# A change to a kernel

A Trainium2 kernel in Tile. Each change is traced through the code before it is run; then its result is given, and at the end why.

## The inputs

From the reference program:

~~~python
D_MODEL = 1024
BATCH = 1
SEQ = 256
DEPTH = 2
CHUNK = 64
N_A_LAYERS = DEPTH // 2
N_B_LAYERS = DEPTH - N_A_LAYERS
A_HEADS = 8
A_HEAD_K = 128
A_HEAD_V = 128
A_QK_WIDTH = A_HEADS * A_HEAD_K
A_V_WIDTH = A_HEADS * A_HEAD_V
A_CONV = 4
A_CONV_WIDTH = 2 * A_QK_WIDTH + A_V_WIDTH
A_IN_WIDTH = 2 * A_QK_WIDTH + 2 * A_V_WIDTH + 2 * A_HEADS
B_HEADS = 16
B_HEAD_DIM = 64
B_WIDTH = B_HEADS * B_HEAD_DIM
LEFT_CHUNKS = 8
BAND = (LEFT_CHUNKS + 1) * CHUNK
REL_CLIP = 256
FFN_DIM = 2816
FFN_CONV = 3
EPS = 1e-6
NEG_INF = -1e30
DEPTH_2 = 1
CTX_LEN = 256
GRID_W = 64
RET_HEADS = 4
RET_DK = 128
RET_DV = 128
RET_CHUNK = 128
RET_W = RET_HEADS * RET_DV
RET_SCALE = RET_DK ** -0.5
ATT_HEADS = 8
ATT_KV_HEADS = 2
ATT_GROUP = ATT_HEADS // ATT_KV_HEADS
ATT_HD = 64
ATT_W = ATT_HEADS * ATT_HD
ATT_SCALE = ATT_HD ** -0.5
Q_BLOCK = 128
MIX_W = RET_W + ATT_W
D_FF = 4 * D_MODEL
ROPE_BASE = 10000.0
RQ_OFF = 0
RK_OFF = RQ_OFF + RET_HEADS * RET_DK
RG_OFF = RV_OFF + RET_W
def setup_inputs(seed=0):
    out = dict(first_inputs(seed))
    for name, value in second_inputs(seed + 1).items():
        if name != "x":
            out[name + "_2"] = value
    return out
def setup_inputs(seed=0):
    import zlib
    import numpy as np
    out = dict(_drawn_inputs(seed))
    spreads = {}
    factors = {'a_out_norm': 4.377,
     'kv_norm': 8.0,
     'b_norm': 8.0,
     'b_rel_bias': 4.945,
     'f_norm': 2.922,
     'f_conv_b': 5.925,
     'final_norm': 2.784,
     'norm1_g_2': 8.0,
     'norm2_g_2': 8.0,
     'ret_gn_g_2': 8.0,
     'q_norm_g_2': 8.0,
     'k_norm_g_2': 8.0,
     'final_norm_g_2': 2.738}
    for name, (base, spread) in spreads.items():
        noise = np.random.default_rng([zlib.crc32(name.encode()), seed]).standard_normal(out[name].shape)
        drawn = base * np.exp(spread * noise) if base else spread * noise
        out[name] = jnp.asarray(drawn.astype(out[name].dtype))
    for name, factor in factors.items():
        out[name] = (out[name] * factor).astype(out[name].dtype)
    return out
~~~

## The kernel

This version passes the check below. Parts that the changes do not touch are left out, as marked.

~~~python
from contextlib import ExitStack, contextmanager
import numpy as np
import concourse.bass as bass
import concourse.tile as tile
from concourse import bacc, mybir
from concourse._compat import with_exitstack
from concourse.bass_utils import run_bass_kernel_spmd
F32 = mybir.dt.float32
F32R = mybir.dt.float32r
AF = mybir.ActivationFunctionType
ALU = mybir.AluOpType
AX = mybir.AxisListType
PSUM = bass.MemoryType.PSUM
S = 256
D = 1024
KD = 8
FF = 2816
KF = 22
FF2 = 4096
EPS = 1e-6
GAINS = ["a_norm", "f_norm0", "f_norm1", "kv_norm", "b_norm", "final_norm",
         "norm1", "norm2", "final2"]
COLS = {}
# ... lines 24 to 30 left out
NPAR = _off
CMAT = ["tri", "suf", "maskM", "maskA"] + [f"lo{1 << i}" for i in range(7)]
def const_mats():
    r = np.arange(128)
    i, j = r[:, None], r[None, :]
    m = {}
    m["tri"] = (i <= j).astype(np.float32)
    m["suf"] = (i > j).astype(np.float32)
    m["maskM"] = np.where(i > j, 0.0, 1e30).astype(np.float32)
    m["maskA"] = np.where(j >= i, 0.0, -1e30).astype(np.float32)
    for e in range(7):
        s = 1 << e
        m[f"lo{s}"] = ((j // s % 2 == 0) & (i // s == j // s + 1)).astype(np.float32)
    return np.ascontiguousarray(np.concatenate([m[n] for n in CMAT], axis=1))
def rope_consts():
# ... lines 46 to 51 left out
    col = np.tile(np.arange(64, dtype=f32), 4)
# ... lines 53 to 59 left out
def dist_consts():
    j = np.arange(256)[:, None]
    i = np.arange(256)[None, :]
    m = [np.maximum(i - j, 0), np.maximum(j - i, 0), i + 256 - j, 256 - i + j]
    a = np.stack(m).astype(np.float32)
    return np.ascontiguousarray(a.reshape(4, 2, 128, 256).transpose(2, 0, 1, 3))
def units(w, c):
    k, n = w.shape
    return np.ascontiguousarray(
        w.reshape(k // 128, 128, n // c, c).transpose(2, 1, 0, 3)).reshape(n // c, 128, k // 128 * c)
def prep(x, a_norm, a_w_in, a_conv, a_A_log, a_dt_bias, a_out_norm, a_w_out, kv_norm, w_kv, b_norm,
         b_w_q, b_rel_bias, b_w_out, f_norm, f_w_up, f_conv, f_conv_b, f_w_down, final_norm, c_2,
         ctx_2, c_ctx_2, w_mod_2, b_mod_2, norm1_g_2, norm2_g_2, w_in_2, w_out_2, ret_log_rate_2,
         ret_gn_g_2, q_norm_g_2, k_norm_g_2, w_ff1_2, w_ff2_2, final_norm_g_2):
    def col(v):
        v = np.asarray(v)
        return v.reshape(-1, 128).T
    def bc(v):
        return np.broadcast_to(np.asarray(v).reshape(1, -1), (128, np.asarray(v).size))
    def t8(v):
        return np.ascontiguousarray(v.reshape(S, KD, 128).transpose(2, 1, 0))
# ... lines 81 to 84 left out
    ba_sgn[0:8] = -1.0
    parts = [col(a_norm[0]), col(f_norm[0]), col(f_norm[1]), col(kv_norm), col(b_norm[0]),
             col(final_norm), col(norm1_g_2[0]), col(norm2_g_2[0]), col(final_norm_g_2),
             col(a_conv[0]), col(f_conv[0]), col(f_conv[1]), col(f_conv_b[0]), col(f_conv_b[1]),
# ... lines 89 to 122 left out
    d["w_mod"] = np.ascontiguousarray(w_mod_2[0].T).reshape(48, 128, D)
    d["cb"] = np.ascontiguousarray(bc(c_2[0]))
    d["ccb"] = np.ascontiguousarray(bc(c_ctx_2))
    w = w_in_2[0]
# ... lines 127 to 138 left out
def tile_kernel(ctx: ExitStack, tc: tile.TileContext, I: dict, out: bass.AP, dbg=None, stop=None):
    nc = tc.nc
    dbg = dbg or {}
    V, A, T, G = nc.vector, nc.scalar, nc.tensor, nc.gpsimd
# ... lines 143 to 145 left out
    def after(i, j):
        tc.add_manual_dep(i.ins, j.ins.name, mybir.DependencyInfo(
            mybir.DependencyClass.NoSync, mybir.DependencyReason.DATA), reason="order")
    def act(out, in_, func, **kw):
        def chain(i):
            if state["last"] is not None:
                tc.add_manual_dep(i.ins, state["last"].name, mybir.DependencyInfo(
                    mybir.DependencyClass.NoSync, mybir.DependencyReason.DATA), reason="table sets")
            state["last"] = i.ins
        name = tables.get(func)
        if name and name != state["set"]:
            chain(A.preload_act_table_set(name))
            state["set"] = name
        i = A.activation(out, in_, func, **kw)
        if name:
            chain(i)
        return i
    def dump(name, ap):
        if name in dbg:
            nc.sync.dma_start(out=dbg[name], in_=ap)
    cst = ctx.enter_context(tc.tile_pool(name="cst", bufs=1))
    rawp = ctx.enter_context(tc.tile_pool(name="rawp", bufs=3))
    hip = ctx.enter_context(tc.tile_pool(name="hip", bufs=3))
    lop = ctx.enter_context(tc.tile_pool(name="lop", bufs=3))
    hp = ctx.enter_context(tc.tile_pool(name="hp", bufs=1))
    tp = ctx.enter_context(tc.tile_pool(name="tp", bufs=2))
    cur = {}
    @contextmanager
    def psum(name, mm, **roles):
        with tc.tile_pool(name=name, bufs=1, space=PSUM) as p:
            before = {k: cur.get(k) for k in ("p", "mm", "roles")}
            cur.update(p=p, mm=mm, roles=roles)
            yield
            cur.update(before)
    def axp(shape, name="ax"):
        for tag, (bufs, names) in cur["roles"].items():
            if name in names:
                return cur["p"].tile(shape, F32, name=name, tag=tag, bufs=bufs)
        raise KeyError(name)
    def mmp(name="mm"):
        return cur["p"].tile([128, 2, S], F32, name=name, tag="mm", bufs=cur["mm"])
    par = cst.tile([128, NPAR], F32, name="par", tag="par")
    nc.sync.dma_start(out=par, in_=I["par"])
    h = hp.tile([128, KD, S], F32, name="h", tag="h")
    for p in range(4):
        nc.sync.dma_start(out=h[:, 2 * p:2 * p + 2, :], in_=I["xT"][:, 2 * p:2 * p + 2, :])
    def pc(name, i=0, n=1):
        o = COLS[name][0] + i
        return par[:, o:o + n]
    def gain(name, k):
        return pc("gains", GAINS.index(name) * 8 + k)
    ones = cst.tile([128, 128], F32, name="ones", tag="ones")
    G.memset(ones, 1.0)
    epst = cst.tile([128, 1], F32, name="epst", tag="epst")
    G.memset(epst, EPS)
    modp = ctx.enter_context(tc.tile_pool(name="modp", bufs=1))
    mod = modp.tile([128, 48], F32, name="mod", tag="mod")
    modc = modp.tile([128, 16], F32, name="modc", tag="modc")
    ident = modp.tile([128, 128], F32, name="ident", tag="ident")
    nc.sync.dma_start(out=ident, in_=I["ident"])
    mcp = modp.tile([128, 2, 16], F32, name="mcp", tag="mcp")
    def bc_mid(ap, n):
        return ap.unsqueeze(1).to_broadcast([ap.shape[0], n, ap.shape[1]])
    def wload(src, kt, c, parts=1):
        raw = rawp.tile([128, kt, c], F32, name="raw", tag="raw")
        hi = hip.tile([128, kt, c], F32R, name="whi", tag="whi")
        lo = lop.tile([128, kt, c], F32R, name="wlo", tag="wlo")
        for i in range(parts):
            ks = slice(i * kt // parts, (i + 1) * kt // parts)
            cur["wdma"] = nc.sync.dma_start(out=raw[:, ks], in_=src.rearrange("p (k c) -> p k c", k=kt)[:, ks])
            A.copy(hi[:, ks], raw[:, ks])
            V.tensor_tensor(out=lo[:, ks], in0=raw[:, ks], in1=hi[:, ks], op=ALU.subtract)
        return hi, lo
    def mm3(ps, lh, ll, rh, rl, first, last):
        T.matmul(ps, lh, rh, start=first, stop=False)
        T.matmul(ps, lh, rl, start=False, stop=False)
        T.matmul(ps, ll, rh, start=False, stop=last)
    def proj_T(w, x, kt=KD, c=256):
        (wh, wl), (xh, xl) = w, x
        ps = mmp()
        for j in range(c // 128):
            for k in range(kt):
                cs = slice(j * 128, j * 128 + 128)
                mm3(ps[:, j, :], wh[:, k, cs], wl[:, k, cs], xh[:, k, :], xl[:, k, :],
                    k == 0, k == kt - 1)
        return ps
    def proj_N(w, x):
        (wh, wl), (xh, xl) = w, x
        ps = mmp()
        for t in range(2):
            ts = slice(t * 128, t * 128 + 128)
            for k in range(KD):
                T.matmul(ps[:, t, :], xh[:, k, ts], wh[:, k, :], start=k == 0, stop=False)
                T.matmul(ps[:, t, :], xh[:, k, ts], wl[:, k, :], start=False, stop=False)
                T.matmul(ps[:, t, :], xl[:, k, ts], wh[:, k, :], start=False, stop=k == KD - 1)
        return ps
    def sumsq_add(acc, src_pair, first):
        sq = tp.tile([128, 2, S], F32, name="sq", tag="sq")
        if first:
            act(acc, src_pair, AF.Square)
        else:
            act(sq, src_pair, AF.Square)
            V.tensor_tensor(out=acc, in0=acc, in1=sq, op=ALU.add)
    def rstd_of(ps, n, shape, tag="rstd", bufs=1):
        y = tp.tile(shape, F32, name="ry", tag="ry" + tag, bufs=bufs)
        act(y, ps, AF.Ln, bias=epst, scale=1.0 / n)
        act(y, y, AF.Exp, scale=-0.5)
        t = tp.tile(shape, F32, name="rt", tag="rt" + tag, bufs=bufs)
        act(t, y, AF.Square)
        V.scalar_tensor_tensor(out=t, in0=ps, scalar=n * EPS, in1=t, op0=ALU.add, op1=ALU.mult)
        V.tensor_scalar(out=t, in0=t, scalar1=-0.5 / n, scalar2=1.5, op0=ALU.mult, op1=ALU.add)
        V.tensor_tensor(out=t, in0=t, in1=y, op=ALU.mult)
        return t
    def rstd_fin(acc):
        ps = axp([128, S])
        T.matmul(ps, ones, acc[:, 0, :], start=True, stop=False)
        T.matmul(ps, ones, acc[:, 1, :], start=False, stop=True)
        return rstd_of(ps, D, [128, S])
    def sumsq(src):
        acc = tp.tile([128, 2, S], F32, name="acc", tag="acc", bufs=1)
        for p in range(4):
            sumsq_add(acc, src[:, 2 * p:2 * p + 2, :], p == 0)
        return acc
    xgp = ctx.enter_context(tc.tile_pool(name="xgp", bufs=1))
    def xg_tiles():
        return (xgp.tile([128, KD, S], F32R, name="xgh", tag="xgh"),
                xgp.tile([128, KD, S], F32R, name="xgl", tag="xgl"))
    def split_gain(xg, src, gname, u):
        for k in (2 * u, 2 * u + 1):
            act(xg[0][:, k, :], src[:, k, :], AF.Identity, scale=gain(gname, k))
            V.scalar_tensor_tensor(out=xg[1][:, k, :], in0=src[:, k, :], scalar=gain(gname, k),
                                   in1=xg[0][:, k, :], op0=ALU.mult, op1=ALU.subtract)
    def times_rstd(ps, rstd):
        u = tp.tile([128, 2, S], F32, name="un", tag="xn")
        V.tensor_tensor(out=u, in0=ps, in1=bc_mid(rstd, 2), op=ALU.mult)
        return u
    def split_mod(pool, src, rstd, gm, sh, names=("xh", "xl")):
        xh, xl = (pool.tile([128, KD, S], F32R, name=n, tag=n, bufs=1) for n in names)
        for k in range(KD):
            xn = tp.tile([128, S], F32, name="xm", tag="xn")
            V.scalar_tensor_tensor(out=xn, in0=src[:, k, :], scalar=gm[:, k:k + 1], in1=rstd,
                                   op0=ALU.mult, op1=ALU.mult)
            act(xh[:, k, :], xn, AF.Identity, bias=sh[:, k:k + 1])
            V.scalar_tensor_tensor(out=xl[:, k, :], in0=xn, scalar=sh[:, k:k + 1], in1=xh[:, k, :],
                                   op0=ALU.add, op1=ALU.subtract)
        return xh, xl
    def split_norm(pool, src, rstd, gname, sfx=""):
        xh = pool.tile([128, KD, S], F32R, name="xh", tag="xh" + sfx, bufs=1)
        xl = pool.tile([128, KD, S], F32R, name="xl", tag="xl" + sfx, bufs=1)
        for p in range(4):
            xn = tp.tile([128, 2, S], F32, name="xn", tag="xn")
# ... lines 297 to 304 left out
    def residual(h, u, ps, gate):
        hs = h[:, 2 * u:2 * u + 2, :]
        if gate is None and ps[0] is ps[1]:
            V.tensor_tensor(out=hs, in0=hs, in1=ps[0], op=ALU.add)
        else:
            for j in range(2):
                k = 2 * u + j
                V.scalar_tensor_tensor(out=h[:, k, :], in0=ps[j][:, j, :],
                                       scalar=1.0 if gate is None else gate[:, k:k + 1],
                                       in1=h[:, k, :], op0=ALU.mult, op1=ALU.add)
    def out_residual(wname, x, h, gate=None, nxt=None):
        xg = xg_tiles() if nxt else None
        acc = tp.tile([128, 2, S], F32, name="acc", tag="acc", bufs=1)
        for u in range(4):
            ps = proj_T(wload(I[wname][u], KD, 256), x)
            residual(h, u, [ps] * 2, gate)
            if nxt:
                split_gain(xg, h, nxt, u)
            sumsq_add(acc, h[:, 2 * u:2 * u + 2, :], u == 0)
        return h, acc, xg
    def delta(h):
        with psum("psd", 3, a=(1, ("ax", "rp", "kk", "kp", "kq", "vp", "ss")), z=(2, ("zp", "up", "sp", "wp")),
                  p=(2, ("pp", "xp", "vn", "op"))), \
                tc.tile_pool(name="ph0", bufs=1) as ph, tc.tile_pool(name="ph0b", bufs=2) as pb:
            cm = ph.tile([128, len(CMAT), 128], F32, name="cm", tag="cm")
            nc.sync.dma_start(out=cm, in_=I["cm"].rearrange("p (n c) -> p n c", c=128))
            wba = ph.tile([128, KD, 16], F32, name="wba", tag="P00")
            nc.sync.dma_start(out=wba, in_=I["w_ba"].rearrange("p (k c) -> p k c", k=KD))
            M = {n: cm[:, i, :] for i, n in enumerate(CMAT)}
            epsq = ph.tile([128, 1], F32, name="epsq", tag="epsq")
            G.memset(epsq, EPS * EPS * 128)
            xg = xg_tiles()
            for u in range(4):
                split_gain(xg, h, "a_norm", u)
            w0 = wload(I["w_a"][0], KD, 256, parts=4)
            rstd = rstd_fin(sumsq(h))
            wbh = ph.tile([128, KD, 16], F32R, name="wbh", tag="P01")
            wbl = ph.tile([128, KD, 16], F32R, name="wbl", tag="P10")
# ... lines 343 to 345 left out
            for k in range(KD):
                mm3(ps, wbh[:, k, :], wbl[:, k, :], xg[0][:, k, :], xg[1][:, k, :], k == 0, k == KD - 1)
            bar = ph.tile([16, S], F32, name="bar", tag="P11")
            V.tensor_tensor(out=bar, in0=ps, in1=rstd[0:16, :], op=ALU.mult)
            act(bar, bar, AF.Identity, bias=pc("ba_bias")[0:16, :], scale=pc("ba_sgn")[0:16, :])
            ps = axp([128, 2, 16])
            for c in range(2):
                T.transpose(ps[:, c, :], bar[:, c * 128:c * 128 + 128], ident[0:16, 0:16])
            sm = [128, 2, 16]
            zt = ph.tile(sm, F32, name="zt", tag="zt")
            V.tensor_copy(zt, ps)
            e = ph.tile(sm, F32, name="spe", tag="spe")
            u1 = ph.tile(sm, F32, name="spu", tag="spu")
            cr = ph.tile(sm, F32, name="spc", tag="spc")
# ... lines 360 to 369 left out
            beta = ph.tile([128, 2, 8], F32, name="beta", tag="beta")
            act(beta, e[:, :, 0:8], AF.Exp, scale=-1.0)
            al = ph.tile([128, 8], F32, name="al", tag="al")
            act(al, pc("A_log", 0, 8), AF.Exp)
            g = ph.tile([128, 2, 8], F32, name="g", tag="g")
# ... lines 375 to 383 left out
            gc = ph.tile([128, 2, 8], F32, name="gc", tag="gc")
            V.tensor_copy(gc, ps[:, :, 0:8])
            esuf = ph.tile([128, 8], F32, name="esuf", tag="esuf")
            act(esuf, ps[:, 0, 8:16], AF.Exp)
            nbe = ph.tile([128, 8], F32, name="nbe", tag="nbe")
# ... lines 389 to 394 left out
            gcr = ph.tile([8, S], F32, name="gcr", tag="X00")
            V.tensor_copy(gcr, ps)
            def conv4(ps, j0):
                y = pb.tile([128, 2, S], F32, name="cv", tag="cv")
                for j in range(2):
                    ch = j0 + j
                    act(y[:, j, :], ps[:, j, :], AF.Identity, scale=pc("a_conv", 72 + ch))
                    for s in range(1, 4):
                        V.scalar_tensor_tensor(out=y[:, j, s:], in0=ps[:, j, :S - s],
                                               scalar=pc("a_conv", (3 - s) * 24 + ch),
                                               in1=y[:, j, s:], op0=ALU.mult, op1=ALU.add)
                return y
            kT = ph.tile([128, 8, S], F32, name="kT", tag="kT")
            qT = ph.tile([128, 8, S], F32, name="qT", tag="qT")
            kv4 = [128, 4, 128]
            ke0 = ph.tile([128, 8, 128], F32, name="ke0", tag="ke0")
            kb1 = ph.tile([128, 8, 128], F32, name="kb1", tag="kb1")
            bv = ph.tile([128, 2, 8, 128], F32, name="bv", tag="bv")
            Mt, Pt, at = {}, {}, {}
            er = ph.tile([128, 8, 128], F32, name="er", tag="er")
            def grp(ap, c, hg):
                return ap[:, hg * 4:hg * 4 + 4, c * 128:c * 128 + 128]
            for hg in range(2):
                for c in range(2):
# ... lines 419 to 422 left out
                    a = ph.tile(kv4, F32, name="at", tag=f"at{c}{hg}")
                    m = ph.tile(kv4, F32, name="M", tag=f"M{c}{hg}")
# ... lines 425 to 431 left out
                    if c == 1:
                        act(er[:, hg * 4:hg * 4 + 4, :], rp, AF.Exp)
                    at[c, hg], Mt[c, hg] = a, m
            x = split_norm(ph, h, rstd, "a_norm")
            for u in range(4):
                w = wload(I["w_a"][u], KD, 256) if u else w0
                un = times_rstd(proj_T(w, xg), rstd)
                act(kT[:, 2 * u:2 * u + 2, :], conv4(un, 8 + 2 * u), AF.Silu)
            for u in range(4):
                ks = kT[:, 2 * u:2 * u + 2, :]
                sq = tp.tile([128, 2, S], F32, name="ksq", tag="sq")
                act(sq, ks, AF.Square)
                ps2 = axp([128, 2, S], "zp" if u % 2 else "pp")
                T.matmul(ps2, ones, sq, start=True, stop=True)
                r = tp.tile([128, 2, S], F32, name="kr", tag="xn")
# ... lines 447 to 462 left out
            for hg in range(2):
                for c in range(2):
# ... lines 465 to 467 left out
                    for hh in range(4):
                        hd = hg * 4 + hh
                        if c == 0:
                            act(ke0[:, hd, :], kp[:, hh, :], AF.Identity, scale=esuf[:, hd:hd + 1])
                        else:
                            act(kb1[:, hd, :], kp[:, hh, :], AF.Identity, scale=nbe[:, hd:hd + 1])
            mbuf = [xgp.tile([128, 4, 4, 128], F32, name="mbuf", tag=t) for t in ("xgh", "xgl")]
            nm = 0
            Xt = {}
            for key in Mt:
                X = ph.tile(kv4, F32, name="X", tag=f"X{key[0]}{key[1]}")
                V.tensor_tensor(out=X, in0=Mt[key], in1=bc_mid(M["lo1"], 4), op=ALU.mult)
                V.tensor_tensor(out=X, in0=bc_mid(ident, 4), in1=X, op=ALU.subtract)
                P = ph.tile(kv4, F32, name="P", tag=f"P{key[0]}{key[1]}")
                V.transpose(out=P, in_=X)
                Xt[key], Pt[key] = X, P
            for s in (2, 4, 8, 16, 32, 64):
                for key in Mt:
# ... lines 486 to 492 left out
                    z = tp.tile(kv4, F32, name="Z", tag="xn")
# ... lines 494 to 499 left out
                    if s < 64:
                        Xn = X
                        if s < 32:
                            V.transpose(out=Xn, in_=Pn)
                        else:
                            xp = axp(kv4, "xp")
                            for hh in range(4):
# ... lines 507 to 514 left out
            for hg in range(2):
                for c in range(2):
                    kq = axp(kv4, "kq")
                    for hh in range(4):
                        cs = slice(c * 128, c * 128 + 128)
                        T.matmul(kq[:, hh, :], kT[:, hg * 4 + hh, cs], qT[:, hg * 4 + hh, cs],
                                 start=True, stop=True)
                    V.tensor_tensor(out=at[c, hg], in0=kq, in1=at[c, hg], op=ALU.mult)
                V.tensor_tensor(out=er[:, hg * 4:hg * 4 + 4, :], in0=er[:, hg * 4:hg * 4 + 4, :],
                                in1=grp(qT, 1, hg), op=ALU.mult)
            for u in range(4):
# ... lines 526 to 533 left out
                for j in range(2):
                    for c in range(2):
                        hd = 2 * u + j
                        act(bv[:, c, hd, :], vp[:, c, j, :], AF.Identity,
                                     scale=beta[:, c, hd:hd + 1])
            for hg in range(2):
                H = [hg * 4 + hh for hh in range(4)]
# ... lines 541 to 543 left out
                u0 = ph.tile(kv4, F32, name="u0", tag=f"X0{hg}")
# ... lines 545 to 548 left out
                s1 = ph.tile(kv4, F32, name="s1", tag=f"X1{hg}")
# ... lines 550 to 553 left out
                wt = ph.tile(kv4, F32, name="wt", tag=f"M0{hg}")
# ... lines 555 to 559 left out
                vn = ph.tile(kv4, F32, name="vn", tag=f"M1{hg}")
                A.copy(vn, vp)
                for c in range(2):
                    op = axp(kv4, "op")
                    for hh in range(4):
                        if c == 0:
                            T.matmul(op[:, hh, :], u0[:, hh, :], at[0, hg][:, hh, :], start=True, stop=True)
                        else:
                            T.matmul(op[:, hh, :], s1[:, hh, :], er[:, H[hh], :], start=True, stop=False)
                            T.matmul(op[:, hh, :], vn[:, hh, :], at[1, hg][:, hh, :], start=False, stop=True)
                    act(at[c, hg], op, AF.Copy)
            zs = ph.tile([128, 8, S], F32, name="zs", tag="kT")
            def gates(u):
                ps = proj_T(wload(I["w_a"][12 + u], KD, 256), x)
                act(zs[:, 2 * u:2 * u + 2, :], ps, AF.Silu)
            gates(0)
            gates(1)
            for hg in range(2):
                for c in range(2):
                    o = at[c, hg]
                    qs = tp.tile(kv4, F32, name="qsq", tag="sq")
                    act(qs, grp(qT, c, hg), AF.Square, scale=EPS ** 0.5 * 128)
                    sq = tp.tile(kv4, F32, name="osq", tag="sq")
                    act(sq, o, AF.Square)
                    ss = axp(kv4, "sp" if c else "op")
                    T.matmul(ss, ones, sq, start=True, stop=False)
                    T.matmul(ss, ones, qs, start=False, stop=True)
                    r = tp.tile(kv4, F32, name="orr", tag="xn")
# ... lines 588 to 592 left out
            yh = ph.tile([128, KD, S], F32R, name="yh", tag="xh")
            yl = ph.tile([128, KD, S], F32R, name="yl", tag="xl")
            for hg in range(2):
                for c in range(2):
                    r = at[c, hg]
                    V.scalar_tensor_tensor(out=r, in0=r, scalar=pc("a_on"), in1=grp(zs, c, hg),
                                           op0=ALU.mult, op1=ALU.mult)
# ... lines 600 to 604 left out
    def conv_ffn(h, acc, xg, l, nxt, also, also_up):
        with psum(f"psf{l}", 6, a=(1, ("ax",))), \
                tc.tile_pool(name=f"pf{l}", bufs=1) as ph, tc.tile_pool(name=f"pf{l}b", bufs=2) as pb:
            rstd = rstd_fin(acc)
            x = split_norm(ph, h, rstd, f"f_norm{l}")
            hh_ = ph.tile([128, KF, S], F32R, name="hidh", tag="hidh")
            hl_ = ph.tile([128, KF, S], F32R, name="hidl", tag="hidl")
            for c in range(KF):
                ps = proj_T(wload(I[f"w_up{l}"][c], KD, 256), xg if c < 3 else x)
                if c < 3:
                    ps = times_rstd(ps, rstd)
                y = pb.tile([128, 2, S], F32, name="fy", tag="fy")
                for j in range(2):
                    ch = j * KF + c
                    act(y[:, j, :], ps[:, j, :], AF.Identity, scale=pc(f"f_conv{l}", 88 + ch),
                                 bias=pc(f"f_b{l}", ch))
                    for s in range(1, 3):
                        V.scalar_tensor_tensor(out=y[:, j, s:], in0=ps[:, j, :S - s],
                                               scalar=pc(f"f_conv{l}", (2 - s) * 44 + ch),
                                               in1=y[:, j, s:], op0=ALU.mult, op1=ALU.add)
                sg = pb.tile([128, S], F32, name="fsg", tag="fsg")
                act(sg, y[:, 0, :], AF.Silu)
                E = V
                E.tensor_tensor(out=sg, in0=sg, in1=y[:, 1, :], op=ALU.mult)
                cur["at"] = A.copy(hh_[:, c, :], sg)
                E.tensor_tensor(out=hl_[:, c, :], in0=sg, in1=hh_[:, c, :], op=ALU.subtract)
                also_up(c)
            return down(f"w_dn{l}", 11, (hh_, hl_), h, nxt=nxt, also=also and (lambda i: also(ph, i)))
    def down(wname, kt, x, h, gate=None, nxt=None, also=None):
        xg = xg_tiles() if nxt else None
        acc = tp.tile([128, 2, S], F32, name="acc", tag="acc", bufs=1)
        xh, xl = x
        for u in range(4):
            pj = [mmp()] * 2 if u else [mmp(), mmp()]
            for i in range(4):
                j, b = (i // 2, i % 2) if u else (i % 2, i // 2)
                wh, wl = wload(I[wname][2 * (2 * u + j) + b], kt, 128)
                if also:
# ... lines 643 to 649 left out
            if nxt:
                split_gain(xg, h, nxt, u)
            sumsq_add(acc, h[:, 2 * u:2 * u + 2, :], u == 0)
        return h, acc, xg
    def chunk_attention(h, acc, xg):
        with psum("psa", 3, s=(2, ("sp",)), p=(2, ("pp",)), o=(1, ("op", "ax"))), \
                tc.tile_pool(name="pa", bufs=1) as ph, tc.tile_pool(name="pab", bufs=2) as pb:
            rstd = rstd_fin(acc)
            rcol = ph.tile([128, 2], F32, name="rcol", tag="rcol")
            rps = axp([128, 2])
            for t in range(2):
                T.matmul(rps[:, t:t + 1], rstd[0:1, 128 * t:128 * t + 128], ones[0:1, 0:1],
                         start=True, stop=True)
            V.tensor_copy(rcol, rps)
            xq = split_norm(ph, h, rstd, "b_norm", "q")
            kT = ph.tile([128, 8, S], F32, name="kT1", tag="kT1")
            qT = ph.tile([128, 8, S], F32, name="qT1", tag="qT1")
            vt = ph.tile([128, 2, D], F32, name="vt", tag="vt")
            oh = ph.tile([128, KD, S], F32R, name="oh", tag="oh")
            ol = ph.tile([128, KD, S], F32R, name="ol", tag="ol")
            def project_k(u):
                ps = proj_T(wload(I["w_k"][u], KD, 256), xg)
                cur["at"] = V.tensor_tensor(out=kT[:, 2 * u:2 * u + 2, :], in0=ps, in1=bc_mid(rstd, 2),
                                            op=ALU.mult)
            def project(u):
                ps = proj_T(wload(I["w_q"][u], KD, 256), xq)
                cur["at"] = A.copy(qT[:, 2 * u:2 * u + 2, :], ps)
                bg(1)
                ps = proj_N(wload(I["w_v"][u], KD, 256), xg)
                for t in range(2):
                    cur["at"] = act(vt[:, t, 256 * u:256 * u + 256], ps[:, t, :], AF.Identity,
                                    scale=rcol[:, t:t + 1])
            def heads(cn):
                rb = pb.tile([128, 2, 384], F32, name="rb", tag="rb")
                nc.sync.dma_start(out=rb, in_=I["rb"][:, 2 * cn:2 * cn + 2, :])
                pts = []
                for e in range(2):
                    pr = slice(64 * e, 64 * e + 64)
                    sp = axp([128, 384], "sp")
                    T.matmul(sp[:, 0:128], qT[pr, cn, 0:128], kT[pr, cn, 0:128], start=True, stop=True)
                    T.matmul(sp[:, 128:384], qT[pr, cn, 128:256], kT[pr, cn, :], start=True, stop=True)
                    s = pb.tile([128, 384], F32, name="s", tag="s", bufs=4)
                    V.scalar_tensor_tensor(out=s, in0=sp, scalar=0.125, in1=rb[:, e, :],
                                           op0=ALU.mult, op1=ALU.add)
                    mx = pb.tile([128, 2], F32, name="mx", tag="mx", bufs=4)
                    V.tensor_reduce(out=mx[:, 0:1], in_=s[:, 0:128], axis=AX.X, op=ALU.max)
                    V.tensor_reduce(out=mx[:, 1:2], in_=s[:, 128:384], axis=AX.X, op=ALU.max)
                    V.tensor_scalar(out=mx, in0=mx, scalar1=-1.0, scalar2=None, op0=ALU.mult)
                    sm = pb.tile([128, 2], F32, name="sm", tag="sm", bufs=4)
                    act(s[:, 0:128], s[:, 0:128], AF.Exp, bias=mx[:, 0:1], accum_out=sm[:, 0:1])
                    act(s[:, 128:384], s[:, 128:384], AF.Exp, bias=mx[:, 1:2],
                                 accum_out=sm[:, 1:2])
                    V.reciprocal(sm, sm)
                    dg = pb.tile([128, 2, 128], F32, name="dg", tag="dg", bufs=3)
                    for t in range(2):
                        V.tensor_scalar(out=dg[:, t, :], in0=ident, scalar1=sm[:, t:t + 1], scalar2=None,
                                        op0=ALU.mult)
                    pp = axp([128, 384], "pp")
                    T.matmul(pp[:, 0:128], s[:, 0:128], dg[:, 0, :], start=True, stop=True)
                    T.matmul(pp[:, 128:256], s[:, 128:256], dg[:, 1, :], start=True, stop=True)
                    T.matmul(pp[:, 256:384], s[:, 256:384], dg[:, 1, :], start=True, stop=True)
                    pt = pb.tile([128, 384], F32, name="pt", tag=f"pt{e}")
                    A.copy(pt, pp)
                    pts.append(pt)
                op = axp([128, S], "op")
                for e in range(2):
                    pr = slice(64 * e, 64 * e + 64)
                    vc = slice(cn * 128 + 64 * e, cn * 128 + 64 * e + 64)
                    T.matmul(op[pr, 0:128], vt[:, 0, vc], pts[e][:, 0:128], start=True, stop=True)
                    T.matmul(op[pr, 128:256], vt[:, 0, vc], pts[e][:, 128:256], start=True, stop=False)
                    T.matmul(op[pr, 128:256], vt[:, 1, vc], pts[e][:, 256:384], start=False, stop=True)
                cur["at"] = A.copy(oh[:, cn, :], op)
                V.tensor_tensor(out=ol[:, cn, :], in0=op, in1=oh[:, cn, :], op=ALU.subtract)
            for u in range(4):
                project_k(u)
                bg(1)
            project(0)
            bg(1)
            for u in range(4):
                if u < 3:
                    project(u + 1)
                    bg(1)
                heads(2 * u)
                bg(1 + (u == 3))
                heads(2 * u + 1)
            return out_residual("w_bo", (oh, ol), h, nxt="f_norm1")
    def modulation(pool, order):
        cb = {}
        for n in ("c", "cc"):
            if n == "c" or min(order) < 16:
                cb[n] = pool.tile([128, D], F32, name=n + "b", tag=n + "b")
                nc.sync.dma_start(out=cb[n], in_=I[n + "b"])
                act(cb[n], cb[n], AF.Silu)
        for j in order:
            raw = pool.tile([128, D], F32, name="mraw", tag="mraw", bufs=2 if "cc" in cb else 3)
            after(nc.sync.dma_start(out=raw, in_=I["w_mod"][j]), cur["at"])
            for i in range(2 if j < 16 else 0):
                cs = slice(512 * i, 512 * i + 512)
                junk = tp.tile([128, 512], F32, name="junk", tag="sq")
                V.scalar_tensor_tensor(out=junk, in0=raw[:, cs], scalar=1.0, in1=cb["cc"][:, cs],
                                       op0=ALU.mult, op1=ALU.mult, accum_out=mcp[:, i, j:j + 1])
            G.tensor_tensor(out=raw, in0=raw, in1=cb["c"], op=ALU.mult)
            yield
            after(A.activation(raw, raw, AF.Identity, accum_out=mod[:, j:j + 1]), cur["at"])
    def mod_end():
        V.tensor_tensor(out=modc, in0=mcp[:, 0, :], in1=mcp[:, 1, :], op=ALU.add)
        V.tensor_tensor(out=modc, in0=modc, in1=pc("b_mod", 0, 16), op=ALU.add)
        V.tensor_tensor(out=mod, in0=mod, in1=pc("b_mod", 0, 48), op=ALU.add)
    def bg(n):
        for _ in range(n):
            next(cur["bg"], None)
    def mod_gain(pool, gname, m, i):
        gm = pool.tile([128, 8], F32, name="gm", tag="gm" + gname + str(i))
        o = GAINS.index(gname) * 8
        V.scalar_tensor_tensor(out=gm, in0=m[:, 8 * i:8 * i + 8], scalar=1.0, in1=pc("gains", o, 8),
                               op0=ALU.add, op1=ALU.mult)
        return gm
    cx = {}
    def context_split(ph):
        cT = ph.tile([128, KD, S], F32, name="cT", tag="xh")
        nc.sync.dma_start(out=cT, in_=I["ctxT"])
        acc = ph.tile([128, 2, S], F32, name="cacc", tag="cacc")
        for p in range(4):
            sumsq_add(acc, cT[:, 2 * p:2 * p + 2, :], p == 0)
        cx["x"] = split_mod(xgp, cT, rstd_fin(acc), mod_gain(ph, "norm1", modc, 1), modc, names=("xgh", "xgl"))
    def context(ph):
        cx["kT"] = ph.tile([128, 4, S], F32, name="ckT", tag="ckT")
        cx["v"] = ph.tile([128, 2, 512], F32, name="cv", tag="ckv")
        cx["kall"] = ph.tile([128, 512], F32, name="kall", tag="kall")
        cx["vall"] = ph.tile([128, 4, 128], F32, name="vall", tag="vall")
    def tok_transpose(dst, src, n, name="tt"):
        ps = axp([128, n, S], name)
        for j in range(n):
            for t in range(2):
                T.transpose(ps[:, j, t * 128:t * 128 + 128], src[:, t, j * 128:j * 128 + 128], ident)
        A.copy(dst, ps)
    def head_rstd(pool, ps, n, tag):
        sq = tp.tile([128, 2, n * 64], F32, name="hsq", tag="sq")
        act(sq, ps, AF.Square)
        ss = pool.tile([128, 2, n], F32, name="hss", tag="hss" + tag)
        V.tensor_reduce(out=ss, in_=sq.rearrange("p t (n d) -> p t n d", d=64), axis=AX.X, op=ALU.add)
        return rstd_of(ss, 64, [128, 2, n], "h" + tag)
    def rope(pool, ps, cos, sin, n, d, r=None):
# ... lines 793 to 795 left out
        if r is not None:
            xr = tp.tile(shp, F32, name="xr", tag="xn")
            V.tensor_tensor(out=xr, in0=x, in1=r.unsqueeze(3).to_broadcast(shp), op=ALU.mult)
            x = xr
        o = pool.tile([128, 2, n * d], F32, name="rot", tag="rot", bufs=2)
        o4 = o.rearrange("p t (n d) -> p t n d", d=d)
        V.tensor_tensor(out=o4, in0=x, in1=cos.unsqueeze(2).to_broadcast(shp), op=ALU.mult)
        b = tp.tile(shp, F32, name="rb", tag="sq")
# ... lines 804 to 810 left out
    def second(h, acc):
        with tc.tile_pool(name="pt", bufs=1) as ph, tc.tile_pool(name="ptb", bufs=2) as pb, \
                psum("pst", 2, t=(1, ("tt", "ax")), s=(2, ("sp", "rs")), p=(2, ("pp", "ro", "rt")),
                     o=(1, ("op",))):
            rp = ph.tile([128, 2, 384], F32, name="rope", tag="rope")
# ... lines 816 to 820 left out
            acc = tp.tile([128, 2, S], F32, name="acc", tag="acc", bufs=1)
# ... lines 822 to 826 left out
            dump("x2", h)
            x = split_mod(ph, h, rstd_fin(acc), mod_gain(ph, "norm1", mod, 1), mod)
            for u in range(2):
                ps = proj_N(wload(I["w_in2"][2 + u], KD, 256), cx["x"])
                k = pb.tile([128, 2, 256], F32, name="ck", tag="rot")
# ... lines 832 to 839 left out
            kc = pb.tile([128, 2, 2, 64], F32, name="kc", tag="rot")
# ... lines 841 to 846 left out
            qtab = ph.tile([128, 2, 2, 64], F32, name="qtab", tag="qtab")
            ktab = ph.tile([128, 2, 2, 64], F32, name="ktab", tag="ktab")
# ... lines 849 to 854 left out
            ds = ph.tile([128, 4, 2, S], F32, name="ds", tag="ds")
            nc.sync.dma_start(out=ds, in_=I["dist"])
            lg = ph.tile([128, 8], F32, name="lg", tag="lg")
            y = ph.tile([128, 8], F32, name="lgy", tag="lgy")
            u1 = ph.tile([128, 8], F32, name="lgu", tag="lgu")
# ... lines 860 to 867 left out
            lns = ph.tile([128, 1], F32, name="lns", tag="lns")
            G.memset(lns, float(np.log(128.0 ** -0.5)))
            rqT = ph.tile([128, 4, S], F32, name="rqT", tag="rqT")
            rkT = ph.tile([128, 4, S], F32, name="rkT", tag="rkT")
            rv = ph.tile([128, 2, 512], F32, name="rv", tag="rv")
            sg = ph.tile([128, 2, 512], F32, name="sg", tag="sg")
            aqT = ph.tile([128, 4, S], F32, name="aqT", tag="aqT")
            oh = xgp.tile([128, KD, S], F32R, name="oh", tag="xgh")
            ol = xgp.tile([128, KD, S], F32R, name="ol", tag="xgl")
            c2 = [128, 2, S]
            def ret_qk(u):
                ps = proj_N(wload(I["w_in2"][u], KD, 256), x)
                o = rope(pb, ps, rcos, rsin, 2, 128)
                dst = rkT if u >= 2 else rqT
                tok_transpose(dst[:, 2 * (u % 2):2 * (u % 2) + 2, :], o, 2)
            def ret_v(u):
                ps = proj_N(wload(I["w_in2"][4 + u], KD, 256), x)
                A.copy(rv[:, :, 256 * u:256 * u + 256], ps)
            def ret_gate(u):
                ps = proj_N(wload(I["w_in2"][6 + u], KD, 256), x)
                act(sg[:, :, 256 * u:256 * u + 256], ps, AF.Silu)
            def att_kv():
                ps = proj_N(wload(I["w_in2"][10], KD, 256), x)
                A.copy(cx["vall"][:, 2:4, :], ps[:, :, 128:256])
                r = head_rstd(ph, ps[:, :, 0:128], 2, "k")
                o = rope(pb, ps[:, :, 0:128], ktab[:, 0], ktab[:, 1], 2, 64, r)
                tok_transpose(cx["kall"][:, 256:512].unsqueeze(1), o, 1)
            def att_q(u):
                ps = proj_N(wload(I["w_in2"][8 + u], KD, 256), x)
                r = head_rstd(ph, ps, 4, "q")
                o = rope(pb, ps, qtab[:, 0], qtab[:, 1], 4, 64, r)
                tok_transpose(aqT[:, 2 * u:2 * u + 2, :], o, 2)
            def retention(hd):
                gf, gb = lg[:, hd:hd + 1], lg[:, 4 + hd:5 + hd]
                gl = pb.tile(c2, F32, name="gl", tag="gl", bufs=1)
                gx = pb.tile(c2, F32, name="gx", tag="gx", bufs=1)
                gt = pb.tile(c2, F32, name="gt", tag="gt", bufs=1)
                act(gt, ds[:, 1], AF.Identity, scale=gb)
                V.scalar_tensor_tensor(out=gl, in0=ds[:, 0], scalar=gf, in1=gt, op0=ALU.mult, op1=ALU.add)
                act(gl, gl, AF.Exp, bias=lns)
# ... lines 908 to 911 left out
                gt = pb.tile(c2, F32, name="gt", tag="gt", bufs=1)
# ... lines 913 to 915 left out
                sT = pb.tile([128, 4, S], F32, name="sT", tag="sT", bufs=1)
# ... lines 917 to 924 left out
                for t in range(2):
                    for j in range(4):
                        vv = cx["v"][:, j, vc] if j < 2 else rv[:, j - 2, vc]
                        T.matmul(ro[:, t, :], sT[:, j, 128 * t:128 * t + 128], vv,
                                 start=j == 0, stop=j == 3)
                mu = pb.tile([128, 2], F32, name="mu", tag="mu")
                V.tensor_reduce(out=mu, in_=ro, axis=AX.X, op=ALU.add)
                V.tensor_scalar(out=mu, in0=mu, scalar1=-1.0 / 128, scalar2=None, op0=ALU.mult)
                oc = pb.tile([128, 2, 128], F32, name="oc", tag="oc")
                os_ = pb.tile([128, 2, 128], F32, name="os", tag="os", bufs=1)
                va = pb.tile([128, 2], F32, name="va", tag="va")
                for t in range(2):
                    act(oc[:, t, :], ro[:, t, :], AF.Identity, bias=mu[:, t:t + 1])
                    act(os_[:, t, :], oc[:, t, :], AF.Square, accum_out=va[:, t:t + 1])
                r = rstd_of(va, 128, [128, 2], "g", bufs=2)
                for t in range(2):
# ... lines 941 to 943 left out
                for t in range(2):
                    T.transpose(rt[:, 128 * t:128 * t + 128], oc[:, t, :], ident)
                act(oh[:, hd, :], rt, AF.Identity, scale=pc("gn", hd))
                V.scalar_tensor_tensor(out=ol[:, hd, :], in0=rt, scalar=pc("gn", hd), in1=oh[:, hd, :],
                                       op0=ALU.mult, op1=ALU.subtract)
            def attention(pr):
                op = axp([128, S], "op")
                for t in range(2):
                    pts = []
                    for e in range(2):
# ... lines 954 to 957 left out
                        mx = pb.tile([128, 1], F32, name="mx2", tag="mx2", bufs=4)
                        V.tensor_reduce(out=mx, in_=sp, axis=AX.X, op=ALU.max)
                        V.tensor_scalar(out=mx, in0=mx, scalar1=-0.125, scalar2=None, op0=ALU.mult)
                        s = pb.tile([128, 512], F32, name="s2", tag="s2", bufs=3)
                        sm = pb.tile([128, 1], F32, name="sm2", tag="sm2", bufs=4)
                        act(s, sp, AF.Exp, bias=mx, scale=0.125, accum_out=sm)
                        V.reciprocal(sm, sm)
                        dg = pb.tile([128, 128], F32, name="dg2", tag="dg2", bufs=3)
                        V.tensor_scalar(out=dg, in0=ident, scalar1=sm, scalar2=None, op0=ALU.mult)
                        pp = axp([128, 4, 128], "pp")
                        for j in range(4):
                            T.matmul(pp[:, j, :], s[:, 128 * j:128 * j + 128], dg, start=True, stop=True)
                        pt = pb.tile([128, 4, 128], F32, name="pt2", tag=f"pt2{e}")
                        A.copy(pt, pp)
                        pts.append(pt)
                    for j in range(4):
                        for e in range(2):
# ... lines 975 to 990 left out
            retention(2)
            att_q(0)
            retention(3)
            attention(0)
            att_q(1)
            attention(1)
            attention(2)
            attention(3)
            return out_residual("w_o2", (oh, ol), h, mod[:, 16:24])
    def mlp(h, acc):
        with psum("psm2", 6, a=(1, ("ax",))), tc.tile_pool(name="pm", bufs=1) as ph:
            x = split_mod(ph, h, rstd_fin(acc), mod_gain(ph, "norm2", mod, 4), mod[:, 24:32])
            hh_ = ph.tile([128, 32, S], F32R, name="hidh", tag="hidh")
            hl_ = ph.tile([128, 32, S], F32R, name="hidl", tag="hidl")
            for u in range(16):
                ps = proj_T(wload(I["w_f1"][u], KD, 256), x)
                us = slice(2 * u, 2 * u + 2)
                r = tp.tile([128, 2, S], F32, name="rl", tag="sq")
                act(r, ps, AF.Relu)
                act(r, r, AF.Square)
                A.copy(hh_[:, us, :], r)
                V.tensor_tensor(out=hl_[:, us, :], in0=r, in1=hh_[:, us, :], op=ALU.subtract)
            h, acc, _ = down("w_f2", 16, (hh_, hl_), h, mod[:, 40:48])
            dump("x4", h)
            rstd = rstd_fin(acc)
            for k in range(KD):
                V.scalar_tensor_tensor(out=h[:, k, :], in0=h[:, k, :], scalar=gain("final2", k), in1=rstd,
                                       op0=ALU.mult, op1=ALU.mult)
                if k % 2:
                    nc.sync.dma_start(out=out[:, k - 1:k + 1, :], in_=h[:, k - 1:k + 1, :])
    def check(name):
        if stop == name:
            raise Stop
    try:
        h, acc, xg = delta(h)
        dump("h0", h)
        check("l0")
        with tc.tile_pool(name="macc", bufs=1) as mp:
            cur["bg"] = modulation(mp, range(16, 34))
            h, acc, xg = conv_ffn(h, acc, xg, 0, "kv_norm", None, lambda i: bg(i < 19))
        dump("h1", h)
        check("f0")
        with tc.tile_pool(name="macc2", bufs=1) as mp:
            cur["bg"] = modulation(mp, range(0, 16))
            h, acc, xg = chunk_attention(h, acc, xg)
        dump("h2", h)
        check("l1")
        with tc.tile_pool(name="macc3", bufs=1) as mp:
            cur["bg"] = modulation(mp, range(34, 48))
            h, acc, _ = conv_ffn(h, acc, xg, 1, None,
                                 lambda ph, i: (mod_end(), context_split(ph)) if i == 6 else None,
                                 lambda i: bg(i < 15))
        dump("h3", h)
        dump("mod", mod)
        dump("modc", modc)
        check("f1")
        h, acc, _ = second(h, acc)
        dump("x3", h)
        check("s")
        mlp(h, acc)
    except Stop:
        pass
def build(d, out_shape, dbg=None, stop=None):
    nc = bacc.Bacc("TRN2", target_bir_lowering=False, num_devices=1)
    I = {k: nc.dram_tensor(k, v.shape, mybir.dt.from_np(v.dtype), kind="ExternalInput").ap()
         for k, v in d.items()}
    o = nc.dram_tensor("out_0_dram", out_shape, F32, kind="ExternalOutput").ap()
    O = {k: nc.dram_tensor("dbg_" + k, s, F32, kind="ExternalOutput").ap() for k, s in (dbg or {}).items()}
    with tile.TileContext(nc) as tc:
        tile_kernel(tc, I, o, dbg=O, stop=stop)
    return nc
def kernel(**inputs):
    d = prep(**{k: np.asarray(v) for k, v in inputs.items()})
    nc = build(d, (128, KD, S))
    r = run_bass_kernel_spmd(nc, [d], core_ids=[0])
    o = r.results[0]["out_0_dram"]
    return np.ascontiguousarray(o.transpose(2, 1, 0)).reshape(1, S, D)
~~~

## The check

Each version is built for the chip and then run in the instruction-level simulator with its race detector on. The run must end, and the outputs must be finite and agree with the reference within bounds. A version can fail by a data race, a semaphore race, a deadlock, NaN or inf, wrong values, a read of memory that it has not written, or a refusal by the build. The simulator fills memory that was never written with NaN and refuses most reads of bytes that still belong to an earlier tile. Tile gives a tile its slot at its first write; tiles of one tag take their slots in the order in which the code first writes them, while other ready work may be reordered; a deadlock over slots is found when the kernel is built. The race detector takes semaphore waits and drains, with what follows from them, as order. Queue order serves between TensorE's matmuls and transposes, except in the row-tile case below; on another engine it does not order a compute instruction's write after an earlier compute instruction's read, whatever the distance. It also counts as data races, when nothing orders them, two engines on one PSUM bank and 32-partition quadrant, reads included; two matmuls from different row tiles of one tiling mode into one bank and quadrant; and two Pool instructions in which different Q7 cores both read or both write the same 16 partitions, the cores being counted from each operand's start partition. A wait on an engine's compute instruction covers its earlier compute instructions. Most reads of SBUF or PSUM bytes last written under another tensor's name are refused, padding included.

## Change 1, to the kernel above

~~~diff
--- before.py
+++ after.py
@@ -688,7 +688,7 @@
                     sp = axp([128, 384], "sp")
                     T.matmul(sp[:, 0:128], qT[pr, cn, 0:128], kT[pr, cn, 0:128], start=True, stop=True)
                     T.matmul(sp[:, 128:384], qT[pr, cn, 128:256], kT[pr, cn, :], start=True, stop=True)
-                    s = pb.tile([128, 384], F32, name="s", tag="s", bufs=4)
+                    s = pb.tile([128, 384], F32, name="s", tag="s", bufs=3)
                     V.scalar_tensor_tensor(out=s, in0=sp, scalar=0.125, in1=rb[:, e, :],
                                            op0=ALU.mult, op1=ALU.add)
                     mx = pb.tile([128, 2], F32, name="mx", tag="mx", bufs=4)
@@ -700,7 +700,7 @@
                     act(s[:, 128:384], s[:, 128:384], AF.Exp, bias=mx[:, 1:2],
                                  accum_out=sm[:, 1:2])
                     V.reciprocal(sm, sm)
-                    dg = pb.tile([128, 2, 128], F32, name="dg", tag="dg", bufs=3)
+                    dg = pb.tile([128, 2, 128], F32, name="dg", tag="dg", bufs=2)
                     for t in range(2):
                         V.tensor_scalar(out=dg[:, t, :], in0=ident, scalar1=sm[:, t:t + 1], scalar2=None,
                                         op0=ALU.mult)
@@ -734,14 +734,17 @@
                 heads(2 * u + 1)
             return out_residual("w_bo", (oh, ol), h, nxt="f_norm1")
     def modulation(pool, order):
+        def total(raw, j):
+            after(A.activation(raw, raw, AF.Identity, accum_out=mod[:, j:j + 1]), cur["at"])
         cb = {}
         for n in ("c", "cc"):
             if n == "c" or min(order) < 16:
                 cb[n] = pool.tile([128, D], F32, name=n + "b", tag=n + "b")
                 nc.sync.dma_start(out=cb[n], in_=I[n + "b"])
                 act(cb[n], cb[n], AF.Silu)
+        ready = []
         for j in order:
-            raw = pool.tile([128, D], F32, name="mraw", tag="mraw", bufs=2 if "cc" in cb else 3)
+            raw = pool.tile([128, D], F32, name="mraw", tag="mraw", bufs=3)
             after(nc.sync.dma_start(out=raw, in_=I["w_mod"][j]), cur["at"])
             for i in range(2 if j < 16 else 0):
                 cs = slice(512 * i, 512 * i + 512)
@@ -749,8 +752,12 @@
                 V.scalar_tensor_tensor(out=junk, in0=raw[:, cs], scalar=1.0, in1=cb["cc"][:, cs],
                                        op0=ALU.mult, op1=ALU.mult, accum_out=mcp[:, i, j:j + 1])
             G.tensor_tensor(out=raw, in0=raw, in1=cb["c"], op=ALU.mult)
+            ready.append((raw, j))
             yield
-            after(A.activation(raw, raw, AF.Identity, accum_out=mod[:, j:j + 1]), cur["at"])
+            if len(ready) == 2:
+                total(*ready.pop(0))
+        yield
+        total(*ready.pop(0))
     def mod_end():
         V.tensor_tensor(out=modc, in0=mcp[:, 0, :], in1=mcp[:, 1, :], op=ALU.add)
         V.tensor_tensor(out=modc, in0=modc, in1=pc("b_mod", 0, 16), op=ALU.add)
~~~

### Trace

1. The hunks, in order.
   - Hunk 1: tag `s` in `heads` goes from 4 to 3 slots of 1536 B per partition, in pool `pab`.
   - Hunk 2: tag `dg` goes from 3 to 2 slots of 1024 B, in the same pool.
   - Hunk 3: in `modulation`, a helper `total(raw, j)` wraps the ScalarE sum into `mod[:, j:j+1]`. A list `ready` is added, and tag `mraw` gets 3 slots of 4096 B in every phase (before, 2 when `ccb` was live).
   - Hunk 4: each `(raw, j)` is queued. After the `yield`, the oldest is totalled only when two are queued. After the loop there is one more `yield`, then a last `total`.

2. Tag `s` with 3 slots. Each `heads(cn)` writes `s` for e=0, then for e=1. The last readers of one `s` are its three matmuls into `pp`. Call 0 takes slots 0 and 1, and call 1 takes slots 2 and 0. Slot 0 then waits for the `pp` matmuls of call 0, e=0. Those need `dg`, `pp` and the exponentials of that same `s`, none of which needs a later `s`. No cycle follows, and Tile generates the wait.

3. Tag `dg` with 2 slots. The third `dg` (call 1, e=0) waits for the matmuls of call 0, e=0 that read `dg[:, 0, :]` and `dg[:, 1, :]`. They write a `pp` tile that `A.copy(pt, pp)` drains. The `pt0` and `pt1` tags have 2 slots each, freed by the `op` matmuls of earlier calls. This closes as in step 2.

4. Space in the attention phase, where `mraw` grows by 4096 B while `s` gives back 1536 and `dg` 1024: net +1536 B.
   - Weights: `raw`, `whi`, `wlo` at 3 x 8192 each make 73728.
   - `h` 8192; `tp` about 12288 plus small tiles near 256; `modp` near 896; `xgp` 16384.
   - `pa`: `xhq`, `xlq`, `kT1`, `qT1`, `vt`, `oh`, `ol` at 8192 each make 57344, plus 32.
   - `pab`: rb 6144, s 4608, dg 2048, pt 6144, mx and sm 256, making 19200.
   - `macc2`: cb 4096, ccb 4096, mraw 12288, making 20480.
   - Constants: `ones` 512, `epst` 32, and `par` of 4 x NPAR, where NPAR is in left-out lines; the printed names suggest 2400 to 2900 B.

   The sum is about 211700 to 212300 B. The Trainium skill's SBUF page gives about 208 KiB usable, or 212992 B. The estimate fits by roughly 1 KB, but the unseen NPAR keeps it from being exact. Nothing printed carries it over the limit.

5. Slots of `mraw`. Does the queue hold more tiles than the tag has? On resuming with two queued, `total(*ready.pop(0))` is traced before the next `pool.tile`. One older tile is then pending, plus the new one. The fourth tile reuses the slot of the first, whose total was traced at the third call, ahead of the fourth tile's DMA. No slot waits on a later instruction. The phases with ids 16..33 and 34..47 already had 3 slots.

6. The `after` edges. `total` uses `cur["at"]` at the moment of tracing, an instruction already traced, so the edge points backwards. Pool writes `raw` in place and ScalarE later reads it; that is a tile dependency for which Tile emits the semaphore. Running the sum one call later does not remove the dependency.

7. How many `next` calls does the generator need now? Take N columns.
   - Call 1: column 0 is loaded and multiplied, queue length 1, yield.
   - Call 2: length is 1, so no total; column 1 is queued, length 2, yield.
   - Call 3: total(column 0), column 2 is queued, yield.
   - Call N: total(column N-3), column N-1 is queued, yield.
   - Call N+1: total(column N-2), the loop ends, and the new bare `yield` suspends.
   - Call N+2: total(column N-1), end.

   Before, call N+1 did the last sum. The need has gone from N+1 to N+2.

8. First phase: `modulation(mp, range(16, 34))`, N = 18, so 20 calls are needed. The driver is `lambda i: bg(i < 19)`, called from `also_up(c)` with c = 0..21. It is true for 0..18, giving 19 calls. `bg` does `next(cur["bg"], None)` once per count. Call 19 performs total for j=32 and stops at the bare `yield`. The total for j=33 is pending.

9. Second phase: `range(0, 16)`, N = 16, so 18 calls are needed. In `chunk_attention`: four after `project_k`; `project(0)` contains one and is followed by one, making 6. Trips u = 0, 1, 2 each give one inside `project`, one after it, and one between heads: 9, making 15. Trip u = 3 gives `bg(1 + True)` = 2, making 17. Call 17 totals j=14, and j=15 stays pending.

10. Third phase: `range(34, 48)`, N = 14, so 16 calls are needed. `bg(i < 15)` gives 15 calls. Column j=47 stays pending.

11. Does anything drain the generators later? Each phase overwrites `cur["bg"]` with a new generator, and the old one is dropped while suspended; closing a suspended generator does not run the code after its `yield`. After the third phase no printed line calls `bg`. Part of `down` is left out (lines 643 to 649). Its printed hook is `also`, which is None in the first phase and runs only `mod_end` and `context_split` in the third. `mod_end` is triggered there at i == 6, and it contains no `bg`.

12. Who else writes `mod[:, 33]`, `mod[:, 15]` and `mod[:, 47]`? `mod` is a tile of pool `modp`, and its only printed writers are the activation's `accum_out` and `mod_end`. There is no memset. `mod_end` executes `V.tensor_tensor(out=mod, in0=mod, in1=pc("b_mod", 0, 48), op=ALU.add)`, which reads all 48 columns. Three of them were never written. `mcp` is unaffected: its sums are traced before the `yield` for every j < 16.

13. What does that read give? `modp` is opened beside the outer pools, before any SBUF pool has been closed, so its bytes belong to no earlier tile. Never-written SBUF reads as NaN in the simulator, so the add leaves NaN in columns 15, 33 and 47. Column 15 enters `mod_gain(ph, "norm1", mod, 1)` and spoils chunk 1·8+7 of x in `second`. Column 33 enters the `norm2` gain and 47 enters the last gate `mod[:, 40:48]`. From there the NaN reaches `out`.

14. Ranking. The missing sums are certain on every schedule, since they are decided while the program is traced. Space in the attention phase is tight but appears to fit, and would otherwise be refused at build. No race or slot cycle was found. The first visible failure should be NaN from `mod_end`'s add over unwritten columns. It could also be labelled a read of never-written memory, but with NaN-filled memory and no earlier owner, NaN on the way is the likelier report.

Verdict before the run: it produces NaN or inf (chance of passing: 2 in 100).

### Result

The version read memory that it had not written, or went out of bounds.

~~~text
RuntimeError: Attempt to read data for sbuf tensor mod_87 (id: 10) accessed memory that's partially uninitialized
~~~

## Trying a fix

Steps 7 to 12 found it: `mod_87` is most likely the tile `mod`, whose columns 33, 15 and 47 stay unwritten when `mod_end` adds. The added bare `yield` needs N+2 calls; the drivers give N+1. A repair must trace both last sums in call N+1.

~~~diff
--- before.py
+++ after.py
@@ -757,5 +757,4 @@
             if len(ready) == 2:
                 total(*ready.pop(0))
-        yield
         total(*ready.pop(0))
     def mod_end():
~~~

Calls 19, 17 and 15 now trace the last two sums of 18, 16 and 14 columns, so all 48 columns of `mod` are written before `mod_end`. The one-call delay and the slot counts stay. The failing version already built, so space fitted. Both last sums need only tiles already loaded and edges to earlier instructions, so no slot cycle appears. A race hidden by the early stop is the remaining risk. Chance of passing: 93 in 100.

The patched version passed the check.

The run confirms the cure: 19, 17 and 15 calls now trace every sum; no chip ran the patched version. Two wordings need correcting. "A repair must trace both last sums in call N+1" is too strict: supplying call N+2 would also issue the sum. "The one-call delay and the slot counts stay" holds except for the last column of each phase, summed in call N+1 as before the change. That delay is given up.

## Why change 1 failed

The code decides this case: a generator's statements run only when it is advanced, so a sum behind a `yield` that no driver passes is absent from the program. In the passing kernel the drivers' counts were exactly N+1 in each phase, which protected the last sum. A chip would be harmed too: leftover bytes would enter the norm1 and norm2 gains and the last gate (not run).

The trace in hindsight. The cause was right, but the way it surfaces was not. Steps 7 to 12 decided it.

Step 13's "Never-written SBUF reads as NaN in the simulator" and step 14's "NaN on the way is the likelier report" are false here: the message shows the read itself refused as partially uninitialized. So the verdict's "it produces NaN or inf" named the wrong failure, and no NaN reached `out`. Step 13's "chunk 1·8+7 of x" is also wrong: 1·8+7 is the column of `mod`, and `mod_gain` puts it in column 7 of `gm`, which scales chunk 7 of the eight chunks of `x`.

The patched version keeps `mraw` at 3 slots, `s` at 3 and `dg` at 2, which settles the tight space in step 4 and the slot questions in steps 2, 3 and 5. Step 4 guessed NPAR. Step 11 took it that the left-out part of `down` makes no `bg` call; the runs agree with that but do not test it phase by phase.

To carry over. When a change delays work inside a generator or adds a `yield`, recount the `next` calls it needs in every phase against those each driver makes, and check that the last deferred item is traced before its result is read.
